# A change to a kernel

A Trainium2 kernel in Tile. Each change is traced through the code before it is run; then its result is given, and at the end why.

## The inputs

From the reference program:

~~~python
D_MODEL = 1024
BATCH = 1
SEQ = 256
DEPTH = 2
N_MIXERS = 2
N_CONV_LAYERS = (DEPTH + 1) // 2
N_ATTN_LAYERS = DEPTH // 2
N_HEADS = 16
HEAD_DIM = D_MODEL // N_HEADS
MOBA_BLOCK = 256
MOBA_TOP_K = 3
Q_CHUNK = 64
CONV_WIDTH = 31
D_FF = 4 * D_MODEL
N_MOD = 6
EPS = 1e-6
kernel_name = "hybrid_conv_moba_adaln_trunk"
_drawn_inputs = setup_inputs
def setup_inputs(seed: int = 0) -> dict:
    key = jax.random.key(seed)
    ks = iter(jax.random.split(key, 32))
    nrm = lambda shape, s: jax.random.normal(next(ks), shape, jnp.float32) * s
    D = D_MODEL
    return {
        "x": nrm((BATCH, SEQ, D), 1.0),
        "c": nrm((BATCH, D), 1.0),
        "ada_w": nrm((DEPTH, D, N_MOD * D), 0.5 * D ** -0.5),
        "ada_b": nrm((DEPTH, N_MOD * D), 0.02),
        "mix_norm_g": 1.0 + nrm((DEPTH, D), 0.1),
        "mlp_norm_g": 1.0 + nrm((DEPTH, D), 0.1),
        "conv_w_in": nrm((N_CONV_LAYERS, D, 2 * D), D ** -0.5),
        "conv_b_in": nrm((N_CONV_LAYERS, 2 * D), 0.02),
        "conv_dw": nrm((N_CONV_LAYERS, CONV_WIDTH, D), CONV_WIDTH ** -0.5),
        "conv_dw_b": nrm((N_CONV_LAYERS, D), 0.02),
        "conv_ln_g": 1.0 + nrm((N_CONV_LAYERS, D), 0.1),
        "conv_ln_b": nrm((N_CONV_LAYERS, D), 0.02),
        "conv_w_out": nrm((N_CONV_LAYERS, D, D), D ** -0.5),
        "conv_b_out": nrm((N_CONV_LAYERS, D), 0.02),
        "attn_w_qkv": nrm((N_ATTN_LAYERS, D, 3 * D), D ** -0.5),
        "attn_q_norm_g": 1.0 + nrm((N_ATTN_LAYERS, HEAD_DIM), 0.1),
        "attn_k_norm_g": 1.0 + nrm((N_ATTN_LAYERS, HEAD_DIM), 0.1),
        "attn_w_o": nrm((N_ATTN_LAYERS, D, D), D ** -0.5),
        "mlp_w1": nrm((DEPTH, D, D_FF), D ** -0.5),
        "mlp_w2": nrm((DEPTH, D_FF, D), D_FF ** -0.5),
    }
def setup_inputs(seed=0):
    import zlib
    import numpy as np
    out = dict(_drawn_inputs(seed))
    spreads = {}
    factors = {'conv_b_in': 8.0,
     'conv_dw_b': 7.632,
     'conv_ln_b': 8.0,
     'conv_b_out': 8.0,
     'attn_q_norm_g': 8.0,
     'attn_k_norm_g': 6.435}
    for name, (base, spread) in spreads.items():
        noise = np.random.default_rng([zlib.crc32(name.encode()), seed]).standard_normal(out[name].shape)
        drawn = base * np.exp(spread * noise) if base else spread * noise
        out[name] = __import__('jax').numpy.asarray(drawn.astype(out[name].dtype))
    for name, factor in factors.items():
        out[name] = (out[name] * factor).astype(out[name].dtype)
    return out
~~~

## The kernel

This version passes the check below. Parts that the changes do not touch are left out, as marked.

~~~python
from contextlib import ExitStack
import concourse.bass as bass
import concourse.tile as tile
from concourse import mybir
from concourse.masks import make_identity
from concourse._compat import with_exitstack
F32 = mybir.dt.float32
F32R = mybir.dt.float32r
I32 = mybir.dt.int32
AF = mybir.ActivationFunctionType
OP = mybir.AluOpType
AX = mybir.AxisListType
P = 128
S = 256
D = 1024
KT = D // P
FF = 4096
H = 16
DH = 64
TAPS = 31
EPS = 1e-6
NE = S + 2
PE_CONV = (2, 3, 4, 5, 6, 7)
DVE_CONV = (0, 1)
@with_exitstack
def trunk(ctx, tc, x, c, ada_w, ada_b, mix_g, mlp_g, w_in, b_in, dw, dw_b, ln_g, ln_b, w_out, b_out,
# ... lines 27 to 30 left out
    const = ctx.enter_context(tc.tile_pool(name="const", bufs=1))
    wp = ctx.enter_context(tc.tile_pool(name="wp", bufs=3))
    work = ctx.enter_context(tc.tile_pool(name="work", bufs=3))
    small = ctx.enter_context(tc.tile_pool(name="small", bufs=4))
    mmp = ctx.enter_context(tc.tile_pool(name="mmp", bufs=4, space=bass.MemoryType.PSUM))
    axp = ctx.enter_context(tc.tile_pool(name="axp", bufs=3, space=bass.MemoryType.PSUM))
    dram = ctx.enter_context(tc.tile_pool(name="dram", bufs=6, space=bass.MemoryType.DRAM))
    def aux(name):
        return axp.tile([P, 512], F32, name=name, tag="ax")
    def held(name):
        return axp.tile([P, 512], F32, name=name, tag="a1", bufs=1)
    def mm_bank(name):
        return mmp.tile([P, 512], F32, name=name, tag="mm")
    clock = [0]
    later = []
    behind = []
    def at(d, f):
        later.append((clock[0] + d, f))
    def tick():
        clock[0] += 1
        due = [x for x in later if x[0] <= clock[0]]
        later[:] = [x for x in later if x[0] > clock[0]]
        for _, f in sorted(due, key=lambda x: x[0]):
            f()
    def drain():
        while later:
            tick()
    def aside(n):
        for _ in range(min(n, len(behind))):
            behind.pop(0)()
    cctx = ExitStack()
    cp = cctx.enter_context(tc.tile_pool(name="conv", bufs=1))
    sp = cctx.enter_context(tc.tile_pool(name="start", bufs=1))
    kctx = ExitStack()
    kp_ = kctx.enter_context(tc.tile_pool(name="keep", bufs=4))
    ident = const.tile([P, P], F32, name="ident")
    make_identity(nc, ident)
    VEC, cols, box = {}, {}, {}
    def v128(ap):
        return ap.rearrange("l (n p) -> (l n) p", p=P)
    def stage(name, parts, eng):
        rows = sp.tile([P, P], F32, name=name + "r")
        at_ = 0
        for nm, ap, n in parts:
            if ap.shape[-1] == P:
                eng.dma_start(rows[at_:at_ + n, :], ap)
            else:
                for h in range(2):
                    eng.dma_start(rows[at_:at_ + 1, h * DH:(h + 1) * DH], ap)
            VEC[nm] = (name, at_)
            at_ += n
        return rows[:at_]
    def stage_t(name, rows):
        n = rows.shape[0]
        ps = aux("vt")
        pe.transpose(ps[:, :n], rows, ident[:n, :n])
        cols[name] = const.tile([P, n], F32, name=name)
        dve.tensor_copy(cols[name], ps[:, :n])
    def warm_up(n):
        ps = aux("wu")
        for _ in range(n):
            pe.matmul(ps[:, :P], ident, ident, start=True, stop=True)
    def V(name, i=0, n=1):
        t, at_ = VEC[name]
        return cols[t][:, at_ + i:at_ + i + n]
    rows_a = stage("va", [("c", v128(c), 8)], sy)
    xt = sp.tile([P, 2 * 1152], F32, name="xt", tag="xt")[:, :2 * D].rearrange("p (t d) -> p t d", t=2)
    sc0 = wp.tile([P, 2048], F32, name="raw", bufs=5)
    sy.dma_start(sc0, ada_w[0, :, D:D + 256].rearrange("(k p) n -> p k n", p=P))
    for t in range(2):
        sy.dma_start(xt[:, t], x[0, t * P:(t + 1) * P, :])
    warm = small.tile([P, 1], F32, name="warm")
    dve.memset(warm, 0.0)
    act.activation(warm, warm, AF.Sigmoid)
    rows_b = stage("vb", [("mix", v128(mix_g), 16), ("adab", v128(ada_b), 96)], act)
    cond = const.tile([P, KT, 32], F32, name="cond")
    dve.memset(cond, 0.0)
    stage_t("va", rows_a)
    csig = small.tile([P, KT], F32, name="csig")
    act.activation(csig, V("c", 0, KT), AF.Sigmoid)
    dve.tensor_mul(cond[:, :, 0], V("c", 0, KT), csig)
    warm_up(8)
    stage_t("vb", rows_b)
    warm_up(0)
    ones2 = const.tile([P, P], F32, name="ones2")
    pool.memset(ones2, 1.0 / S)
    ones1 = const.tile([P, 1], F32, name="ones1")
    pool.memset(ones1, 1.0)
    onesD = const.tile([P, 1], F32, name="onesD")
    pool.memset(onesD, 1.0 / D)
    hsel = const.tile([P, 32], F32, name="hsel")
# ... lines 122 to 124 left out
    xT = const.tile([P, KT, S], F32, name="xT")
    xh = const.tile([P, KT, NE], F32R, name="xh")
    xl = const.tile([P, KT, NE], F32R, name="xl")
    pool.memset(xh[:, :, S:].bitcast(F32), 0.0)
    pool.memset(xl[:, :, S:].bitcast(F32), 0.0)
    rs_ext = const.tile([P, NE], F32, name="rs_ext")
    pool.memset(rs_ext, 1.0)
    mod = const.tile([P, 2, 6, KT], F32, name="mod")
    gm = const.tile([P, 2, 2, KT], F32, name="gm")
    ones32 = const.tile([P, 32], F32, name="ones32")
    pool.memset(ones32, 1.0)
    sel4 = const.tile([P, 4], F32, name="sel4")
    sel = const.tile([P, 32], F32, name="sel")
    pool.tensor_copy(sel4, ident[:, 0:P:32])
    def rsqrt(v, n):
        y = small.tile([P, 16], F32, name="rsq_y", tag="rsq_y")[:, :n]
        t = small.tile([P, 16], F32, name="rsq_t", tag="rsq_t")[:, :n]
        i = small.tile([P, 16], I32, name="rsq_i", tag="rsq_i")[:, :n]
        dve.tensor_scalar(i, v.bitcast(I32), 1, None, op0=OP.logical_shift_right)
        dve.tensor_scalar(y.bitcast(I32), i, -1.0, float(0x5F3759DF), op0=OP.mult, op1=OP.add)
        for _ in range(3):
            dve.tensor_mul(t, y, y)
            dve.scalar_tensor_tensor(t, t, -0.5, v, op0=OP.mult, op1=OP.mult)
            dve.scalar_tensor_tensor(y, t, 1.5, y, op0=OP.add, op1=OP.mult)
        return y
    def raw():
        return wp.tile([P, 2048], F32, name="raw", bufs=5)
    def load(src, into=None):
        r = raw() if into is None else into
        box["load"] = sy.dma_start(r, src).ins
        return r
    def split(r, pool_kt=3, parts=1):
        wh = wp.tile([P, 2048], F32R, name="wh")
        wl = wp.tile([P, 2048], F32R, name="wl")
        n = 2048 // parts
        for a in range(0, 2048, n):
            act.copy(wh[:, a:a + n], r[:, a:a + n])
            m = a + n - 256 * pool_kt
            if m > a:
                dve.tensor_sub(wl[:, a:m], r[:, a:m], wh[:, a:m].bitcast(F32))
            if pool_kt:
                pool.tensor_tensor(wl[:, m:a + n], r[:, m:a + n], wh[:, m:a + n].bitcast(F32), op=OP.subtract)
        return wh, wl
    def kmajor(src):
        return src.rearrange("(k p) n -> p k n", p=P)
    def mm3(ps, wh, wl, ah, al, start, stop, **kw):
        pe.matmul(ps, wh, ah, start=start, stop=False, **kw)
        pe.matmul(ps, wh, al, start=False, stop=False, **kw)
        pe.matmul(ps, wl, ah, start=False, stop=stop, **kw)
        tick()
    def ada_store(l, v, i0, n, ps):
        m = mod[:, l, v, i0:i0 + n]
        b = V("adab", 48 * l + 8 * v + i0, n)
        if len(ps.shape) == 3:
            dve.tensor_add(m.rearrange("p (a b) -> p a b", a=ps.shape[1]), ps,
                           b.rearrange("p (a b) -> p a b", a=ps.shape[1]))
        else:
            dve.tensor_add(m, ps, b)
        if v in (1, 4):
            g = V("mix" if v == 1 else "mlp", 8 * l + i0, n)
            dve.scalar_tensor_tensor(gm[:, l, v // 4, i0:i0 + n], m, 1.0, g, op0=OP.add, op1=OP.mult)
    def ada_q(l, v, q, r):
        r = r.rearrange("p (k n) -> p k n", k=KT)
        ps = aux("ada")
        for k in range(KT):
            g = k % 4
            pe.matmul(ps[32 * g:32 * g + 32, 0:256], cond[:, k, :], r[:, k, :], start=(k < 4), stop=(k >= 4),
                      tile_position=(0, 32 * g), skip_group_check=True)
        rs = work.tile([P, 256], F32, name="ada_s", bufs=2)
        act.copy(rs, ps[:, :256])
        def fin():
            pc = aux("adac")
            for i in range(2):
                pe.matmul(pc[:, i:i + 1], rs[:, i * P:(i + 1) * P], ones1, start=True, stop=True)
            ada_store(l, v, 2 * q, 2, pc[:, :2])
        return fin
    def gemv4(ps, vec32, r, first, last):
        for g in range(4):
            pe.matmul(ps[32 * g:32 * g + 32, 0:256], vec32, r[:, 256 * g:256 * g + 256], start=first, stop=last,
                      tile_position=(0, 32 * g), skip_group_check=True)
    def gemv4_copy(ps):
        rs = work.tile([P, 256], F32, name="ada_s", bufs=2)
        act.copy(rs, ps[:, :256])
        return rs
    def gemv4_cols(rs):
        pc = aux("adac")
        for i in range(2):
            pe.matmul(pc[:, 4 * i:4 * i + 4], rs[:, i * P:(i + 1) * P], sel4, start=True, stop=True)
        return pc[:, :8].rearrange("p (i g) -> p g i", i=2)
    def colsum(vec, put, d=24):
        ps = aux("cs")
        for g in range(4):
            pe.matmul(ps[32 * g:32 * g + 32, 0:256], ones32, vec[:, 256 * g:256 * g + 256], start=True, stop=True,
                      tile_position=(0, 32 * g), skip_group_check=True)
        rs = gemv4_copy(ps)
        at(d, lambda: put(gemv4_cols(rs)))
    ada_ps = {}
    def ada_load(l, v, kp, into=None):
        return load(kmajor(ada_w[l, 2 * kp * P:(2 * kp + 2) * P, v * D:(v + 1) * D]), into)
    def ada_pe(l, v, kp, r, bank=held, js=(0, 1)):
        if kp == 0 and js[0] == 0:
            ada_ps[l, v] = bank("ada")
        for j in js:
            gemv4(ada_ps[l, v], cond[:, 2 * kp + j, :], r[:, 1024 * j:1024 * j + 1024],
                  kp == 0 and j == 0, kp == 3 and j == 1)
        if kp == 3 and js[-1] == 1:
            rs = gemv4_copy(ada_ps[l, v])
            return lambda: ada_store(l, v, 0, KT, gemv4_cols(rs))
    def ada_dve(l, v, kp, d=32, r=None):
        r = ada_load(l, v, kp) if r is None else r
        if kp == 0:
            ada_ps[l, v] = work.tile([P, D], F32, name="ada_a", bufs=2)
        for c0 in (0, 512):
            a = ada_ps[l, v][:, c0:c0 + 512]
            for j in range(2):
                k = 2 * kp + j
                w = r[:, 1024 * j + c0:1024 * j + c0 + 512]
                if k == 0:
                    dve.tensor_scalar(a, w, cond[:, k, 0:1], None, op0=OP.mult)
                else:
                    dve.scalar_tensor_tensor(a, w, cond[:, k, 0:1], a, op0=OP.mult, op1=OP.add)
        def fin():
            colsum(ada_ps[l, v], lambda ps: ada_store(l, v, 0, KT, ps))
        if kp == 3:
            at(d, fin)
    xg = cp.tile([P, 2 * 1152], F32, name="xg")
    xnT = xg[:, :KT * S].rearrange("p (k s) -> p k s", k=KT)
    dq = cp.tile([P, KT, 32], F32, name="dq")
    dwT = cp.tile([P, len(DVE_CONV), TAPS], F32, name="dwT")
    def start_x():
        ins = {}
        for t in range(2):
            for i in range(0, KT, 4):
                ps = aux("xtp")
                for j in range(4):
                    pe.transpose(ps[:, j * P:(j + 1) * P], xt[:, t, (i + j) * P:(i + j + 1) * P], ident)
                ins[i] = (act.copy if i else dve.tensor_copy)(xT[:, i:i + 4, t * P:(t + 1) * P],
                                                              ps.rearrange("p (a b) -> p a b", a=4))
        return ins[0].ins, ins[4].ins
    def token_factors():
        ssq = small.tile([P, 2], F32, name="ssq0")
        for t in range(2):
            act.activation(xg[:, t * D:(t + 1) * D], xt[:, t], AF.Square, accum_out=ssq[:, t:t + 1])
        v0 = small.tile([P, 2], F32, name="v0")
        dve.tensor_scalar(v0, ssq, 1.0 / D, EPS, op0=OP.mult, op1=OP.add)
        r0 = rsqrt(v0, 2)
        def spread():
            ps = aux("r0b")
            for t in range(2):
                pe.transpose(ps[:, t * P:(t + 1) * P], r0[:, t:t + 1].to_broadcast([P, P]), ident)
            dve.tensor_copy(r0x, ps[:, :S])
            for i in range(KT):
                dve.tensor_mul(xnT[:, i, :], xT[:, i, :], r0x)
        at(36, spread)
    def conv_loads():
        Dr = sp.tile([P, D], F32, name="Dr")
        pool.memset(Dr, 0.0)
        for j in range(4):
            sy.dma_start(Dr[32 * j:32 * j + (8 if j < 3 else 7), :], dw[0, j::4, :])
        dwr = sp.tile([TAPS, len(DVE_CONV), P], F32, name="dwr")
        pool.dma_start(dwr, dw[0].rearrange("t (i p) -> t i p", p=P)[:, :len(DVE_CONV), :])
        return Dr, dwr
    def conv_consts(Dr, dwr):
        T = work.tile([P, D], F32, name="Tq", tag="ada_a", bufs=2)
        dve.transpose(T, Dr)
        dve.tensor_copy(dq.rearrange("p a (g q) -> p (a g) q", g=4), T.rearrange("p (n q) -> p n q", q=32)[:, :, :8])
        ps = aux("dwp")
        for i in DVE_CONV:
            pe.transpose(ps[:, TAPS * i:TAPS * (i + 1)], dwr[:, i, :], ident[:TAPS, :TAPS])
        n = len(DVE_CONV)
        dve.tensor_copy(dwT.rearrange("p a b -> p (a b)"), ps[:, :n * TAPS])
    UT, last_sg = {}, []
    def glu(i, psa, psg, ba, bg):
        sg = cp.tile([P, S], F32, name="sg", bufs=3)
        act.activation(sg, psg, AF.Sigmoid, bias=bg)
        last_sg[:] = [sg]
        if i == 5:
            UT[i] = box["vp"].tile([P, 288], F32, name="u5")
        else:
            UT[i] = cp.tile([P, 288], F32, **({"name": "u", "bufs": 3} if i in PE_CONV else {"name": f"u{i}"}))
        pool.memset(UT[i][:, 0:TAPS - 1], 0.0)
        dve.scalar_tensor_tensor(UT[i][:, TAPS - 1:TAPS - 1 + S], psa, ba, sg, op0=OP.add, op1=OP.mult)
        if i in PE_CONV:
            pool.memset(UT[i][:, TAPS - 1 + S:], 0.0)
    GW = {}
    def conv_rep(i):
        n = PE_CONV.index(i)
        if n in (0, 4):
            box["G"] = sp.tile([P, 2 * 1152], F32, name="G2", tag="xt")
        G = (xg if n in (2, 3) else box["G"])[:, 1152 * (n % 2):1152 * (n % 2 + 1)].rearrange("p (g x) -> p g x", g=4)
        W = work.tile([P, D], F32, name="W", tag="ada_a", bufs=2).rearrange("p (g q m) -> p g q m", g=4, q=8)
        pool.tensor_tensor(W, dq[:, i].rearrange("p (g q) -> p g q", g=4)[:, :, :, None].to_broadcast([P, 4, 8, 32]),
                           sel[:, None, None, :].to_broadcast([P, 4, 8, 32]), op=OP.mult)
        for g in range(4):
            ps = aux("rep")
            for r in range(4):
                pe.matmul(ps[32 * r:32 * r + 32, :284], ident[:, 32 * g:32 * g + 32], UT[i][:, r:r + 284],
                          start=True, stop=True, tile_position=(0, 32 * r), skip_group_check=True)
            (act.copy if g % 2 else dve.tensor_copy)(G[:, g, :284], ps[:, :284])
        GW[i] = G, W
    def conv_mm(i, taps, centre=None):
        G, W = GW[i]
        ps = mm_bank("cv")
        for q in range(8):
            for g in range(4):
                pe.matmul(ps[32 * g:32 * g + 32, :S], W[:, g, q, :], G[:, g, 4 * q:4 * q + S],
                          start=(q == 0), stop=(q == 7), tile_position=(0, 32 * g))
        if centre is None:
            act.activation(vT[i], ps[:, :S], AF.Identity, bias=V("dw_b", i))
        else:
            dve.scalar_tensor_tensor(vT[i], ps[:, :S], V("dw_b", i), centre, op0=OP.add, op1=OP.subtract)
            about(i)
        aside(taps)
    def conv_tap(i, t):
        u, v = UT[i], vT[i]
        if t == 0:
            dve.tensor_scalar(v, u[:, 0:S], dwT[:, i, 0:1], V("dw_b", i), op0=OP.mult, op1=OP.add)
        else:
            dve.scalar_tensor_tensor(v, u[:, t:t + S], dwT[:, i, t:t + 1], v, op0=OP.mult, op1=OP.add)
    def load_q(v, q):
        return load(kmajor(ada_w[0, :, v * D + q * 256:v * D + (q + 1) * 256]))
    def load_in(kp, hf):
        r = kp_.tile([P, 2048], F32, name="keep") if hf == 0 else raw()
        for j in range(2):
            sy.dma_start(r[:, 1024 * j:1024 * j + 1024].rearrange("p (a n) -> p a n", a=2),
                         w_in[0, (2 * kp + j) * P:(2 * kp + j + 1) * P, :].rearrange("p (a n) -> p a n", a=2)
                         [:, :, 512 * hf:512 * hf + 512])
        return r
    r0x = sp.tile([P, S], F32, name="r0x")
    def put_h1(i):
        g = gm[:, 0, 0, i:i + 1]
        a = act.activation(xh[:, i, :S], xT[:, i, :], AF.Copy, scale=g)
        b = dve.scalar_tensor_tensor(xl[:, i, :S], xT[:, i, :], g, xh[:, i, :S].bitcast(F32), op0=OP.mult, op1=OP.subtract)
        return a.ins, b.ins
    def put_h2(i):
        h = sp.tile([P, S], F32, name="h", bufs=2)
        act.activation(h, xnT[:, i, :], AF.Identity, bias=mod[:, 0, 0, i:i + 1], scale=gm[:, 0, 0, i:i + 1])
        act.copy(xh[:, i, :S], h)
        dve.tensor_sub(xl[:, i, :S], h, xh[:, i, :S].bitcast(F32))
    def in_mm(kp, wh, wl, outs):
        ns = (0, 4, 1, 5, 2, 6, 3, 7)
        order = [(n, j) for n in ns for j in range(2)] if kp == 3 else [(n, j) for j in range(2) for n in ns]
        for m, (n, j) in enumerate(order):
            i = 2 * kp + j
            o = 1024 * j + n * P
            mm3(outs[n], wh[:, o:o + P], wl[:, o:o + P], xh[:, i, :S], xl[:, i, :S],
                start=(i == 0 and n % 2 == 0), stop=(i == KT - 1), skip_group_check=True)
            if m % 2 == 1:
                aside(1)
    banks = [mm_bank("ci") for _ in range(4)]
    half = [b[:, j * S:(j + 1) * S] for b in banks for j in range(2)]
    rq = {(1, 0): sc0}
    keep = [load_in(0, 0)]
    fin = ada_q(0, 1, 0, rq[1, 0])
    x_ins = start_x()
    fin()
    for i in range(2):
        x_last = put_h1(i)
    pool.tensor_tensor(sel, ident[:, 0:32], ident[:, 32:64], op=OP.add)
    pool.tensor_tensor(sel, sel, ident[:, 64:96], op=OP.add)
    pool.tensor_tensor(sel, sel, ident[:, 96:128], op=OP.add)
    def scale_h(q):
        fin = ada_q(0, 1, q, rq[1, q])
        def go():
            fin()
            for i in (2 * q, 2 * q + 1):
                put_h1(i)
        at(3, go)
    def share(q):
        if q == 0:
            box["sh"] = held("sh")
        for k in (2 * q, 2 * q + 1):
            gemv4(box["sh"], mod[:, 0, 0, k:k + 1].to_broadcast([P, 32]), keep[q][:, 1024 * (k % 2):1024 * (k % 2) + 1024],
                  k == 0, k == KT - 1)
    def shift_h(q):
        fin = ada_q(0, 0, q, rq[0, q])
        def go():
            fin()
            for i in (2 * q, 2 * q + 1):
                put_h2(i)
            at(6, lambda: share(q))
        at(3, go)
    lw = None
    for kp in range(4):
        if kp < 3:
            rq[1, kp + 1] = load_q(1, kp + 1)
            keep.append(load_in(kp + 1, 0))
        else:
            for q in range(3):
                rq[0, q] = load_q(0, q)
            r_h1 = load_in(0, 1)
            rq[0, 3] = load_q(0, 3)
        with tc.issue_after(x_ins[0]), tc.issue_after(x_ins[1]):
            wh, wl = split(keep[kp], 0 if kp < 2 else 3, 2 if kp < 2 else 1)
        if kp < 3:
            at(4, lambda: scale_h(kp + 1))
        else:
            at(4, lambda: shift_h(0))
            at(14, lambda: shift_h(1))
        in_mm(kp, wh, wl, half)
        if kp == 0:
            with tc.issue_after(x_last[0]), tc.issue_after(x_last[1]):
                token_factors()
            rows_c = stage("vc", [("b_in", v128(b_in), 16), ("dw_b", v128(dw_b), 8), ("ln_g", v128(ln_g), 8),
                                  ("ln_b", v128(ln_b), 8), ("b_out", v128(b_out), 8), ("mlp", v128(mlp_g), 16),
                                  ("qn", qn_g, 1), ("kn", kn_g, 1)], pool)
            lw = conv_loads()
    w_h1 = split(r_h1, 3, 2)
    ev = sp.tile([P, 2 * 1152], F32, name="ev", tag="xt")[:, :2 * D].rearrange("p (n s) -> p n s", n=8)
    for b in (0, 2, 1, 3):
        dve.tensor_tensor(ev[:, 2 * b:2 * b + 2, :], banks[b].rearrange("p (a s) -> p a s", a=2),
                          r0x[:, None, :].to_broadcast([P, 2, S]), op=OP.mult)
    banks = [mm_bank("ci") for _ in range(4)]
    half2 = [b[:, j * S:(j + 1) * S] for b in banks for j in range(2)]
    stage_t("vc", rows_c)
    bias0 = const.tile([P, 2, 4], F32, name="bias0")
    vT = {}
    ectx = ExitStack()
    r, r3, r_wo01 = {}, [], []
    def w_out_load(kp):
        return load(kmajor(w_out[0, 2 * kp * P:(2 * kp + 2) * P, :]))
    def early():
        return box["ep"].tile([P, 2048], F32, name="early")
    def shares(pc):
        for a in range(2):
            dve.tensor_add(bias0[:, a].rearrange("p (a b) -> p a b", a=2), pc[:, 2 * a:2 * a + 2],
                           V("b_in", 8 * a, 4).rearrange("p (a b) -> p a b", a=2))
        kctx.close()
        vp = box["vp"] = cctx.enter_context(tc.tile_pool(name="convw", bufs=1))
        vt = vp.tile([P, KT, S], F32, name="vT")
        for i in range(KT):
            vT[i] = vt[:, i, :]
        box["ep"] = ectx.enter_context(tc.tile_pool(name="early", bufs=2))
        r_wo01.extend(w_out_load(kp) for kp in range(2))
        r[2, 0] = ada_load(0, 2, 0)
        r3.append(ada_load(0, 3, 0, early()))
        for i in (0, 1, 2, 3):
            glu(i, ev[:, i, :], ev[:, 4 + i, :], bias0[:, 0, i:i + 1], bias0[:, 1, i:i + 1])
        behind.extend(lambda i=i, t=t: conv_tap(i, t) for i in DVE_CONV for t in range(TAPS))
    at(10, lambda: shift_h(2))
    at(20, lambda: shift_h(3))
    def shares_sum():
        rs = gemv4_copy(box["sh"])
        at(3, lambda: shares(gemv4_cols(rs)))
        at(22, lambda: conv_rep(2))
        at(27, lambda: conv_rep(3))
    at(31, shares_sum)
    for kp in range(4):
        wh, wl = w_h1
        if kp < 3:
            w_h1 = split(load_in(kp + 1, 1), 4, 2)
        in_mm(kp, wh, wl, half2)
        if kp == 0:
            conv_consts(*lw)
    for i in range(4, 8):
        glu(i, half2[i - 4], half2[i], V("b_in", i), V("b_in", 8 + i))
    act.activation(warm, last_sg[0][:, 0:1], AF.Silu)
    wo = [split(t, 5) for t in r_wo01]
    r[2, 1] = ada_load(0, 2, 1)
    fin = {}
    def ada0(v, kp, js=(0, 1)):
        fin[v] = ada_pe(0, v, kp, r[v, kp], js=js)
    vp = box["vp"]
    m0 = vp.tile([P, S], F32, name="m0")
    order = (2, 3, 0, 1, 4, 5, 6, 7)
    lnsq = {}
    def about(i):
        lnsq[i] = vp.tile([P, S], F32, name="sq", bufs=4)
        act.activation(lnsq[i], vT[i], AF.Square)
    def sums(n):
        for z, i in enumerate(order[n:n + 2]):
            for g, src in ((2 * z, vT[i]), (2 * z + 1, lnsq[i])):
                pe.matmul(vps[32 * g:32 * g + 32, :S], ones32, src, start=(n == 0), stop=(n == 6),
                          tile_position=(0, 32 * g), skip_group_check=True)
    for kp in (2, 3):
        r[2, kp] = ada_load(0, 2, kp)
    r3.append(ada_load(0, 3, 1, early()))
    conv_mm(2, 4)
    conv_rep(4)
    conv_mm(3, 4)
    conv_rep(5)
    mps = aux("mean")
    for n in range(2):
        pe.matmul(mps[:, :S], ones2, vT[order[n]], start=(n == 0), stop=(n == 1))
    act.copy(m0, mps[:, :S])
    for kp in range(4):
        r[4, kp] = ada_load(0, 4, kp)
    conv_mm(4, 8, m0)
    conv_rep(6)
    for i in (2, 3):
        dve.tensor_sub(vT[i], vT[i], m0)
        about(i)
    conv_mm(5, 12, m0)
    conv_rep(7)
    aside(100)
    for i in (0, 1):
        b = dve.tensor_sub(vT[i], vT[i], m0)
        about(i)
    with tc.issue_after(b.ins):
        for kp in range(2):
            ada_dve(0, 3, kp, r=r3[kp])
    conv_mm(6, 0, m0)
    for kp in range(3):
        ada0(2, kp)
    vps = mm_bank("var")
    sums(0)
    sums(4)
    conv_mm(7, 0, m0)
    sums(2)
    ada0(2, 3, (0,))
    sums(6)
    rs = gemv4_copy(vps)
    ada0(2, 3, (1,))
    pc = aux("lnc")
    for t in range(2):
        pe.matmul(pc[:, 4 * t:4 * t + 4], rs[:, t * P:(t + 1) * P], sel4, start=True, stop=True)
    ada0(4, 0)
    ada0(4, 1)
    pc = pc[:, :8].rearrange("p (t z m) -> p t z m", t=2, z=2)
    vv = small.tile([P, 2, 2], F32, name="vv")
    dve.tensor_copy(vv, pc[:, :, 0, :])
    dve.tensor_add(vv, vv, pc[:, :, 1, :])
    mean, var = small.tile([P, 2], F32, name="mean"), small.tile([P, 2], F32, name="lnv")
    dve.tensor_scalar(mean, vv[:, :, 0], 1.0 / D, None, op0=OP.mult)
    dve.tensor_scalar(var, vv[:, :, 1], 1.0 / D, EPS, op0=OP.mult, op1=OP.add)
    m2 = small.tile([P, 2], F32, name="m2")
    dve.tensor_mul(m2, mean, mean)
    dve.tensor_sub(var, var, m2)
    rl = rsqrt(var, 2)
    mps = aux("mps")
    for t in range(2):
        pe.transpose(mps[:, t * P:(t + 1) * P], mean[:, t:t + 1].to_broadcast([P, P]), ident)
    mb = vp.tile([P, S], F32, name="mb")
    act.copy(mb, mps[:, :S])
    ada0(4, 2)
    fin[2]()
    rps = aux("rps")
    for t in range(2):
        pe.transpose(rps[:, t * P:(t + 1) * P], rl[:, t:t + 1].to_broadcast([P, P]), ident)
    ada0(4, 3)
    at(2, fin[4])
    ectx.close()
    lp = cctx.enter_context(tc.tile_pool(name="lnout", bufs=1))
    yh = lp.tile([P, KT, S], F32R, name="yh")
    yl = lp.tile([P, KT, S], F32R, name="yl")
    ysplit = {}
    for i in range(KT):
        pool.tensor_tensor(vT[i], vT[i], mb, op=OP.subtract)
        dve.tensor_mul(vT[i], vT[i], rps[:, :S])
        y = vp.tile([P, S], F32, name="sq", bufs=4)
        act.activation(yh[:, i, :], vT[i], AF.Silu, bias=V("ln_b", i), scale=V("ln_g", i))
        act.activation(y, vT[i], AF.Silu, bias=V("ln_b", i), scale=V("ln_g", i))
        ysplit[i] = dve.tensor_sub(yl[:, i, :], y, yh[:, i, :].bitcast(F32))
    act.activation(warm, y[:, 0:1], AF.Exp)
    gqk = const.tile([P, 1], F32, name="gqk")
    dve.scalar_tensor_tensor(gqk, V("qn"), DH ** -0.5, V("kn"), op0=OP.mult, op1=OP.mult)
    def residual_bias():
        gb = small.tile([P, KT], F32, name="gb")
        dve.tensor_mul(gb, mod[:, 0, 2, :], V("b_out", 0, 8))
        for i in range(KT):
            dve.tensor_scalar(xT[:, i, :], xT[:, i, :], gb[:, i:i + 1], None, op0=OP.add)
    at(16, residual_bias)
    wo.append(split(w_out_load(2), 5))
    r3 += [ada_load(0, 3, kp) for kp in (2, 3)]
    for kp in (2, 3):
        with tc.issue_after(ysplit[2 * kp - 4].ins):
            ada_dve(0, 3, kp, 33, r=r3[kp])
    def norm_prep(l, m, i, acc):
        if i == 0:
            act.activation(acc, xT[:, i, :], AF.Square)
        else:
            q = work.tile([P, S], F32, name="nsq")
            act.activation(q, xT[:, i, :], AF.Square)
            (pool if i < 6 else dve).tensor_tensor(acc, acc, q, op=OP.add)
        g = gm[:, l, m, i:i + 1]
        act.activation(xh[:, i, :S], xT[:, i, :], AF.Copy, scale=g)
        dve.scalar_tensor_tensor(xl[:, i, :S], xT[:, i, :], g, xh[:, i, :S].bitcast(F32), op0=OP.mult, op1=OP.subtract)
    def norm_shift(l, v):
        sh = mod[:, l, v, :]
        act.copy(xh[:, :, S], sh)
        dve.tensor_sub(xl[:, :, S], sh, xh[:, :, S].bitcast(F32))
    def norm_scale(acc):
        box = []
        def sums():
            ps = aux("nss")
            for t in range(2):
                pe.matmul(ps[:, t:t + 1], acc[:, t * P:(t + 1) * P], onesD, start=True, stop=True)
            v = small.tile([P, 2], F32, name="nv")
            dve.tensor_scalar(v, ps[:, :2], EPS, None, op0=OP.add)
            box.append(rsqrt(v, 2))
        def spread():
            ps = aux("nrs")
            for t in range(2):
                pe.transpose(ps[:, t * P:(t + 1) * P], box[0][:, t:t + 1].to_broadcast([P, P]), ident)
            dve.tensor_copy(rs_ext[:, :S], ps[:, :S])
        at(17, sums)
        at(36, spread)
    def kouter(src, ah, al, gate, l, m, ready=()):
        banks = [mm_bank("ko") for _ in range(4)]
        o8 = [b[:, j * S:(j + 1) * S] for b in banks for j in range(2)]
        for kp in range(4):
            wh, wl = ready[kp] if kp < len(ready) else split(load(kmajor(src[2 * kp * P:(2 * kp + 2) * P, :])))
            if kp == 3:
                drain()
            nj = [(n, j) for j in range(2) for n in range(8)] if kp < 3 else [(n, j) for n in range(8) for j in range(2)]
            for n, j in nj:
                i = 2 * kp + j
                o = 1024 * j + n * P
                if i == 0:
                    pe.matmul(o8[n], wh[:, o:o + P], ah[:, i, :], start=(n % 2 == 0), stop=False, skip_group_check=True)
                    pe.matmul(o8[n], wl[:, o:o + P], ah[:, i, :], start=False, stop=False, skip_group_check=True)
                    continue
                if i == 1 and n == 0:
                    for q in range(8):
                        pe.matmul(o8[q], wh[:, q * P:(q + 1) * P], al[:, 0, :], start=False, stop=False,
                                  skip_group_check=True)
                        tick()
                mm3(o8[n], wh[:, o:o + P], wl[:, o:o + P], ah[:, i, :], al[:, i, :],
                    start=False, stop=(i == KT - 1), skip_group_check=True)
        acc = work.tile([P, S], F32, name="acc", bufs=2)
# ... lines 645 to 651 left out
    def evict(ps, t):
        dve.tensor_mul(t, ps[:, :NE], rs_ext)
    def six(splits, name, finish):
# ... lines 655 to 658 left out
        for k, f in kf:
            o = 256 * k + P * (f % 2)
            wh, wl = w[f // 2]
            mm3(ps[f][:, :NE], wh[:, o:o + P], wl[:, o:o + P], xh[:, k, :], xl[:, k, :],
                start=(k == 0), stop=(k == KT - 1))
        wh, wl = splits(2)
        for j in range(2):
            ps.append((held, aux)[j](name))
            for k in range(KT):
                o = 256 * k + P * j
                mm3(ps[4 + j][:, :NE], wh[:, o:o + P], wl[:, o:o + P], xh[:, k, :], xl[:, k, :],
                    start=(k == 0), stop=(k == KT - 1))
        for f in range(6):
            finish(ps[f], f)
    def mlp(l, slots):
        def fill():
            for f in slots.pop(0) if slots else ():
                f()
        with tc.tile_pool(name=f"mlp{l}", bufs=1) as mp:
            sh = mp.tile([P, FF // P, S], F32R, name="sh")
            sl = mp.tile([P, FF // P, S], F32R, name="sl")
            def finish(ps, f):
                t = mp.tile([P, NE], F32, name="tx", bufs=3)
                evict(ps, t)
                s = mp.tile([P, S], F32, name="s2", bufs=4)
                act.activation(s, t[:, :S], AF.Relu, bias=t[:, S:S + 1])
                act.activation(sh[:, f, :], s, AF.Square)
                act.activation(s, s, AF.Square)
                dve.tensor_sub(sl[:, f, :], s, sh[:, f, :].bitcast(F32))
            def w1_split(b):
                return split(load(kmajor(w1[l, :, b * 256:(b + 1) * 256])), (4 if b < 3 else 1) if l == 0 else (4 if b < 3 else 0), 2)
            six(w1_split, "m1", finish)
            for _ in range(3):
                fill()
            for b in range(3, FF // 256):
                wh, wl = w1_split(b)
                for j in range(2):
                    f = 2 * b + j
                    ps = mm_bank("m1")
                    for k in range(KT):
                        o = 256 * k + P * j
                        mm3(ps[:, :NE], wh[:, o:o + P], wl[:, o:o + P], xh[:, k, :], xl[:, k, :],
                            start=(k == 0), stop=(k == KT - 1))
                    finish(ps, f)
                fill()
            def put_out(n):
                po = aux("ot")
                for t in range(2):
                    pe.transpose(po[:, t * P:(t + 1) * P], xT[:, n, t * P:(t + 1) * P], ident)
                o = mp.tile([P, S], F32, name="ot", bufs=2)
                act.copy(o, po[:, :S])
                sy.dma_start(out[0, :, n * P:(n + 1) * P].rearrange("(t p) n -> p t n", p=P),
                             o.rearrange("p (t n) -> p t n", t=2))
            if l == 0:
                acc = work.tile([P, S], F32, name="acc", bufs=2)
            for b in range(D // 256):
                ps = [mm_bank("m2") for _ in range(2)]
                for kc in range(4):
                    wh, wl = split(load(kmajor(w2[l, kc * D:(kc + 1) * D, b * 256:(b + 1) * 256])), 1 if l == 0 else 0, 2)
                    for j in range(2):
                        for k in range(KT):
                            o = 256 * k + P * j
                            kk = kc * KT + k
                            mm3(ps[j][:, :S], wh[:, o:o + P], wl[:, o:o + P], sh[:, kk, :], sl[:, kk, :],
                                start=(kk == 0), stop=(kk == FF // P - 1))
                        if kc < 3:
# ... lines 725 to 730 left out
                        else:
                            at(12, lambda n=n: put_out(n))
                    fill()
            if l == 0:
# ... lines 735 to 739 left out
    slots = [[] for _ in range(32)]
    for half, vs in enumerate(seq):
        fs = [lambda l=l, v=v, q=q: ada_dve(l, v, q) for l, v in vs for q in range(4)]
        for n, f in enumerate(fs):
            slots[(1 if half == 0 else 15) + n * 15 // len(fs)].append(f)
    mlp(0, slots)
    with tc.tile_pool(name="attn", bufs=1) as ap:
        dist = ap.tile([P, 384], F32, name="dist")
# ... lines 748 to 753 left out
        slopes = ap.tile([P, H], F32, name="slopes")
        for h in range(H):
            pool.memset(slopes[:, h:h + 1], 2.0 ** (-8.0 * (h + 1) / H))
        oh = ap.tile([P, KT, S], F32R, name="oh")
        ol = ap.tile([P, KT, S], F32R, name="ol")
        qt = (slice(0, 128), slice(128, 384))
        class Heads:
            def __init__(self, b):
                self.b, self.tx, self.p, self.pT = b, {}, {}, {}
            def plan(self, t):
                ts = (2, 5, 11, 24, 26, (30, 40), (52, 70), (60, 78)) if self.b < 3 else (1, 11, 15, 27, 24, (31, 38), (47, 55), (55, 63))
                at(t + ts[0], self.squares)
                at(t + ts[1], self.stats)
                at(t + ts[2], self.norms)
                at(t + ts[3], self.keys)
                at(t + ts[4], self.values)
                for j in range(2):
                    at(t + ts[5][j], lambda j=j: self.scores(j))
                    at(t + ts[6][j], lambda j=j: self.turn(j))
                    at(t + ts[7][j], lambda j=j: self.product(j))
            def squares(self):
                tx = self.tx
                self.q = [ap.tile([P, S], F32, name="q", bufs=4) for _ in range(2)]
                self.k = [ap.tile([P, S], F32, name="k", bufs=4) for _ in range(2)]
                self.sq = {}
                for z, dst in ((0, self.q), (1, self.k)):
                    for j in range(2):
                        t = tx[z, j]
                        sq = self.sq[2 * z + j] = ap.tile([P, S], F32, name="asq", bufs=4)
                        act.activation(sq, t[:, :S], AF.Square, bias=t[:, S:S + 1])
                        dve.tensor_scalar(dst[j], t[:, :S], t[:, S:S + 1], None, op0=OP.add)
            def stats(self):
                st = aux("st")
                for g in range(4):
                    pe.matmul(st[32 * g:32 * g + 32, :S], hsel, self.sq[g], start=True, stop=True,
                              tile_position=(0, 32 * g), skip_group_check=True)
                self.sr = ap.tile([P, S], F32, name="sr", bufs=2)
                act.copy(self.sr, st[:, :S])
            def norms(self):
                st = aux("stt")
                for tt in range(2):
                    pe.transpose(st[:, tt * P:(tt + 1) * P], self.sr[:, tt * P:(tt + 1) * P], ident)
                vs = small.tile([P, 16], F32, name="vs")
                dve.tensor_scalar(vs.rearrange("p (g t h) -> p t g h", g=4, t=2),
                                  st[:, :S].rearrange("p (t g h) -> p t g h", t=2, g=4)[:, :, :, 0:2], EPS, None,
                                  op0=OP.add)
                self.r = rsqrt(vs, 16)
                self.rb = ap.tile([P, 8, DH], F32, name="rb", bufs=2)
                dve.tensor_copy(self.rb, self.r[:, 8:16, None].to_broadcast([P, 8, DH]))
            def values(self):
                pvt = aux("pvt")
                for j in range(2):
                    t = self.tx[2, j]
                    v = ap.tile([P, S], F32, name="v", bufs=4)
                    act.activation(v, t[:, :S], AF.Identity, bias=t[:, S:S + 1])
                    for tt in range(2):
                        pe.transpose(pvt[:, (2 * j + tt) * P:(2 * j + tt + 1) * P], v[:, tt * P:(tt + 1) * P], ident)
                self.vt = ap.tile([P, 4, P], F32, name="vt", bufs=2)
                act.copy(self.vt.rearrange("p a b -> p (a b)"), pvt)
            def keys(self):
                kb = aux("kb")
                for n in range(4):
                    pe.transpose(kb[:, n * P:(n + 1) * P], self.rb[:, 2 * n:2 * n + 2, :].rearrange("p a b -> p (a b)"),
                                 ident)
                for j in range(2):
                    dve.scalar_tensor_tensor(self.k[j], self.k[j], gqk, kb[:, j * S:(j + 1) * S],
                                             op0=OP.mult, op1=OP.mult)
            def scores(self, j):
                hd = 4 * self.b + 2 * j
                bias = ap.tile([P, 2, 384], F32, name="bias", bufs=2)
# ... lines 824 to 830 left out
                p = self.p[j] = ap.tile([P, 2, 384], F32, name="p", bufs=2)
                mx = small.tile([P, 4], F32, name="mx")
                sm = small.tile([P, 4], F32, name="sm")
# ... lines 834 to 850 left out
            def turn(self, j):
                self.pT[j] = ap.tile([P, 2, 384], F32, name="pT", bufs=2)
                for h in range(2):
                    pt = aux("pt")
                    for n in range(3):
                        pe.transpose(pt[:, n * P:(n + 1) * P], self.p[j][:, h, n * P:(n + 1) * P], ident)
                    act.copy(self.pT[j][:, h], pt[:, :384])
            def product(self, j):
                ps = aux("po")[:, :S]
                for n in range(2):
                    for h in range(2):
                        hs = slice(h * DH, (h + 1) * DH)
                        pT = self.pT[j][:, h, 0:256] if n == 0 else self.pT[j][:, h, 256:384]
                        pe.matmul(ps[hs, n * P:], self.vt[:, 2 * j + n, hs], pT, start=(n == 0),
                                  stop=(n == 1), skip_group_check=True)
                i = 2 * self.b + j
                act.copy(oh[:, i, :], ps)
                dve.tensor_sub(ol[:, i, :], ps, oh[:, i, :].bitcast(F32))
        for b in range(4):
            hb = Heads(b)
            def take(ps, n):
                t = hb.tx[n // 2, n % 2] = ap.tile([P, NE], F32, name="tqkv", bufs=8)
                evict(ps, t)
            def qkv_split(z):
                return split(load(kmajor(w_qkv[0, :, z * D + b * 256:z * D + (b + 1) * 256])), 5)
            if b == 0:
                six(qkv_split, "qkv", take)
                hb.plan(0)
            for z in range(3 if b == 0 else 0, 3):
                wh, wl = qkv_split(z)
                if z == 2:
                    hb.plan(7 if b < 3 else 0)
                for j in range(2):
                    ps = mm_bank("qkv")
                    for k in range(KT):
                        o = 256 * k + P * j
                        mm3(ps[:, :NE], wh[:, o:o + P], wl[:, o:o + P], xh[:, k, :], xl[:, k, :],
                            start=(k == 0), stop=(k == KT - 1))
                    take(ps, 2 * z + j)
        kouter(w_o[0], oh, ol, mod[:, 1, 2, :], 1, 1)
    mlp(1, [[]] * 9 + [[lambda q=q: ada_dve(1, 5, q)] for q in range(4)])
_INS = ["x", "c", "ada_w", "ada_b", "mix_norm_g", "mlp_norm_g", "conv_w_in", "conv_b_in", "conv_dw", "conv_dw_b",
        "conv_ln_g", "conv_ln_b", "conv_w_out", "conv_b_out", "attn_w_qkv", "attn_q_norm_g", "attn_k_norm_g",
        "attn_w_o", "mlp_w1", "mlp_w2"]
_OUTS = [((1, 256, 1024), "float32")]
def kernel(**inputs):
# ... lines 897 to 901 left out
    for name in _INS:
        a = np.ascontiguousarray(inputs[name])
        arrays[f"in_{name}_dram"] = a
        args.append(nc.dram_tensor(f"in_{name}_dram", a.shape, mybir.dt.from_np(a.dtype), kind="ExternalInput").ap())
    for i, (shape, dtype) in enumerate(_OUTS):
        args.append(nc.dram_tensor(f"out_{i}_dram", shape, mybir.dt.from_np(np.dtype(dtype)), kind="ExternalOutput").ap())
    with tile.TileContext(nc) as tc:
        trunk(tc, *args)
    r = run_bass_kernel_spmd(nc, [arrays], core_ids=[0])
    return r.results[0]["out_0_dram"]
~~~

## The check

Each version is built for the chip and then run in the instruction-level simulator with its race detector on. The run must end, and the outputs must be finite and agree with the reference within bounds. A version can fail by a data race, a semaphore race, a deadlock, NaN or inf, wrong values, a read of memory that it has not written, or a refusal by the build. The simulator fills memory that was never written with NaN and refuses most reads of bytes that still belong to an earlier tile. Tile gives a tile its slot at its first write; tiles of one tag take their slots in the order in which the code first writes them, while other ready work may be reordered; a deadlock over slots is found when the kernel is built. The race detector takes semaphore waits and drains, with what follows from them, as order. Queue order serves between TensorE's matmuls and transposes, except in the row-tile case below; on another engine it does not order a compute instruction's write after an earlier compute instruction's read, whatever the distance. It also counts as data races, when nothing orders them, two engines on one PSUM bank and 32-partition quadrant, reads included; two matmuls from different row tiles of one tiling mode into one bank and quadrant; and two Pool instructions in which different Q7 cores both read or both write the same 16 partitions, the cores being counted from each operand's start partition. A wait on an engine's compute instruction covers its earlier compute instructions. Most reads of SBUF or PSUM bytes last written under another tensor's name are refused, padding included.

## Change 1, to the kernel above

~~~diff
--- before.py
+++ after.py
@@ -306,24 +306,26 @@
         dve.scalar_tensor_tensor(UT[i][:, TAPS - 1:TAPS - 1 + S], psa, ba, sg, op0=OP.add, op1=OP.mult)
         if i in PE_CONV:
             pool.memset(UT[i][:, TAPS - 1 + S:], 0.0)
-    GW = {}
-    def conv_rep(i):
-        n = PE_CONV.index(i)
-        if n in (0, 4):
-            box["G"] = sp.tile([P, 2 * 1152], F32, name="G2", tag="xt")
-        G = (xg if n in (2, 3) else box["G"])[:, 1152 * (n % 2):1152 * (n % 2 + 1)].rearrange("p (g x) -> p g x", g=4)
+    GW, GS = {}, {}
+    def conv_weights(i):
         W = work.tile([P, D], F32, name="W", tag="ada_a", bufs=2).rearrange("p (g q m) -> p g q m", g=4, q=8)
         pool.tensor_tensor(W, dq[:, i].rearrange("p (g q) -> p g q", g=4)[:, :, :, None].to_broadcast([P, 4, 8, 32]),
                            sel[:, None, None, :].to_broadcast([P, 4, 8, 32]), op=OP.mult)
-        for g in range(4):
+        GW[i] = W
+    def conv_rep(i, g0):
+        n = PE_CONV.index(i)
+        if n in (0, 4) and g0 == 0:
+            box["G"] = sp.tile([P, 2 * 1152], F32, name="G2", tag="xt")
+        G = (xg if n in (2, 3) else box["G"])[:, 1152 * (n % 2):1152 * (n % 2 + 1)].rearrange("p (g x) -> p g x", g=4)
+        for g in (g0, g0 + 1):
             ps = aux("rep")
             for r in range(4):
                 pe.matmul(ps[32 * r:32 * r + 32, :284], ident[:, 32 * g:32 * g + 32], UT[i][:, r:r + 284],
                           start=True, stop=True, tile_position=(0, 32 * r), skip_group_check=True)
             (act.copy if g % 2 else dve.tensor_copy)(G[:, g, :284], ps[:, :284])
-        GW[i] = G, W
+        GS[i] = G
     def conv_mm(i, taps, centre=None):
-        G, W = GW[i]
+        G, W = GS[i], GW[i]
         ps = mm_bank("cv")
         for q in range(8):
             for g in range(4):
@@ -378,6 +380,7 @@
     fin = ada_q(0, 1, 0, rq[1, 0])
     x_ins = start_x()
     fin()
+    warm_up(6)
     for i in range(2):
         x_last = put_h1(i)
     pool.tensor_tensor(sel, ident[:, 0:32], ident[:, 32:64], op=OP.add)
@@ -402,9 +405,11 @@
             fin()
             for i in (2 * q, 2 * q + 1):
                 put_h2(i)
-            at(6, lambda: share(q))
+            at(3, lambda: share(q))
         at(3, go)
     lw = None
+    with tc.issue_after(x_ins[0]), tc.issue_after(x_ins[1]):
+        w_h1 = {0: split(keep[0], 0, 2)}
     for kp in range(4):
         if kp < 3:
             rq[1, kp + 1] = load_q(1, kp + 1)
@@ -414,17 +419,18 @@
                 rq[0, q] = load_q(0, q)
             r_h1 = load_in(0, 1)
             rq[0, 3] = load_q(0, 3)
-        with tc.issue_after(x_ins[0]), tc.issue_after(x_ins[1]):
-            wh, wl = split(keep[kp], 0 if kp < 2 else 3, 2 if kp < 2 else 1)
-        if kp < 3:
-            at(4, lambda: scale_h(kp + 1))
-        else:
-            at(4, lambda: shift_h(0))
-            at(14, lambda: shift_h(1))
-        in_mm(kp, wh, wl, half)
+        wh, wl = w_h1[kp]
         if kp == 0:
             with tc.issue_after(x_last[0]), tc.issue_after(x_last[1]):
                 token_factors()
+        if kp < 3:
+            w_h1[kp + 1] = split(keep[kp + 1], 0 if kp == 0 else 3, 2 if kp == 0 else 1)
+            at(4, lambda: scale_h(kp + 1))
+        else:
+            for q in range(4):
+                at(2 + 4 * q, lambda q=q: shift_h(q))
+        in_mm(kp, wh, wl, half)
+        if kp == 0:
             rows_c = stage("vc", [("b_in", v128(b_in), 16), ("dw_b", v128(dw_b), 8), ("ln_g", v128(ln_g), 8),
                                   ("ln_b", v128(ln_b), 8), ("b_out", v128(b_out), 8), ("mlp", v128(mlp_g), 16),
                                   ("qn", qn_g, 1), ("kn", kn_g, 1)], pool)
@@ -440,7 +446,7 @@
     bias0 = const.tile([P, 2, 4], F32, name="bias0")
     vT = {}
     ectx = ExitStack()
-    r, r3, r_wo01 = {}, [], []
+    r, r_wo01 = {}, []
     def w_out_load(kp):
         return load(kmajor(w_out[0, 2 * kp * P:(2 * kp + 2) * P, :]))
     def early():
@@ -457,30 +463,30 @@
         box["ep"] = ectx.enter_context(tc.tile_pool(name="early", bufs=2))
         r_wo01.extend(w_out_load(kp) for kp in range(2))
         r[2, 0] = ada_load(0, 2, 0)
-        r3.append(ada_load(0, 3, 0, early()))
+        r[2, 1] = ada_load(0, 2, 1)
+        for kp in range(2):
+            r[3, kp] = ada_load(0, 3, kp, early())
         for i in (0, 1, 2, 3):
             glu(i, ev[:, i, :], ev[:, 4 + i, :], bias0[:, 0, i:i + 1], bias0[:, 1, i:i + 1])
         behind.extend(lambda i=i, t=t: conv_tap(i, t) for i in DVE_CONV for t in range(TAPS))
-    at(10, lambda: shift_h(2))
-    at(20, lambda: shift_h(3))
     def shares_sum():
         rs = gemv4_copy(box["sh"])
         at(3, lambda: shares(gemv4_cols(rs)))
-        at(22, lambda: conv_rep(2))
-        at(27, lambda: conv_rep(3))
-    at(31, shares_sum)
+        for i in (2, 3):
+            conv_weights(i)
+            for h in range(2):
+                at(8 * i + 4 * h, lambda i=i, h=h: conv_rep(i, 2 * h))
+    conv_consts(*lw)
+    at(7, shares_sum)
     for kp in range(4):
         wh, wl = w_h1
         if kp < 3:
             w_h1 = split(load_in(kp + 1, 1), 4, 2)
         in_mm(kp, wh, wl, half2)
-        if kp == 0:
-            conv_consts(*lw)
     for i in range(4, 8):
         glu(i, half2[i - 4], half2[i], V("b_in", i), V("b_in", 8 + i))
     act.activation(warm, last_sg[0][:, 0:1], AF.Silu)
     wo = [split(t, 5) for t in r_wo01]
-    r[2, 1] = ada_load(0, 2, 1)
     fin = {}
     def ada0(v, kp, js=(0, 1)):
         fin[v] = ada_pe(0, v, kp, r[v, kp], js=js)
@@ -498,48 +504,56 @@
                           tile_position=(0, 32 * g), skip_group_check=True)
     for kp in (2, 3):
         r[2, kp] = ada_load(0, 2, kp)
-    r3.append(ada_load(0, 3, 1, early()))
+    for kp in range(4):
+        r[4, kp] = ada_load(0, 4, kp)
+    for kp in (2, 3):
+        r[3, kp] = ada_load(0, 3, kp)
     conv_mm(2, 4)
-    conv_rep(4)
     conv_mm(3, 4)
-    conv_rep(5)
+    conv_weights(4)
+    conv_rep(4, 0)
+    conv_rep(4, 2)
+    ada0(2, 0)
+    ada0(2, 1)
+    conv_weights(5)
+    conv_rep(5, 0)
+    conv_rep(5, 2)
     mps = aux("mean")
     for n in range(2):
         pe.matmul(mps[:, :S], ones2, vT[order[n]], start=(n == 0), stop=(n == 1))
     act.copy(m0, mps[:, :S])
-    for kp in range(4):
-        r[4, kp] = ada_load(0, 4, kp)
-    conv_mm(4, 8, m0)
-    conv_rep(6)
+    conv_mm(4, 6, m0)
+    conv_weights(6)
+    conv_rep(6, 0)
+    conv_rep(6, 2)
     for i in (2, 3):
         dve.tensor_sub(vT[i], vT[i], m0)
         about(i)
-    conv_mm(5, 12, m0)
-    conv_rep(7)
+    ada0(2, 2)
+    ada0(2, 3)
+    conv_mm(5, 8, m0)
+    conv_weights(7)
+    conv_rep(7, 0)
+    conv_rep(7, 2)
     aside(100)
     for i in (0, 1):
-        b = dve.tensor_sub(vT[i], vT[i], m0)
+        dve.tensor_sub(vT[i], vT[i], m0)
         about(i)
-    with tc.issue_after(b.ins):
-        for kp in range(2):
-            ada_dve(0, 3, kp, r=r3[kp])
     conv_mm(6, 0, m0)
-    for kp in range(3):
-        ada0(2, kp)
     vps = mm_bank("var")
     sums(0)
     sums(4)
     conv_mm(7, 0, m0)
     sums(2)
-    ada0(2, 3, (0,))
+    ada0(4, 0)
     sums(6)
     rs = gemv4_copy(vps)
-    ada0(2, 3, (1,))
+    ada0(4, 1)
     pc = aux("lnc")
     for t in range(2):
         pe.matmul(pc[:, 4 * t:4 * t + 4], rs[:, t * P:(t + 1) * P], sel4, start=True, stop=True)
-    ada0(4, 0)
-    ada0(4, 1)
+    ada0(4, 2)
+    ada0(4, 3)
     pc = pc[:, :8].rearrange("p (t z m) -> p t z m", t=2, z=2)
     vv = small.tile([P, 2, 2], F32, name="vv")
     dve.tensor_copy(vv, pc[:, :, 0, :])
@@ -556,13 +570,15 @@
         pe.transpose(mps[:, t * P:(t + 1) * P], mean[:, t:t + 1].to_broadcast([P, P]), ident)
     mb = vp.tile([P, S], F32, name="mb")
     act.copy(mb, mps[:, :S])
-    ada0(4, 2)
+    ada0(3, 0)
     fin[2]()
     rps = aux("rps")
     for t in range(2):
         pe.transpose(rps[:, t * P:(t + 1) * P], rl[:, t:t + 1].to_broadcast([P, P]), ident)
-    ada0(4, 3)
+    for kp in (1, 2, 3):
+        ada0(3, kp)
     at(2, fin[4])
+    at(6, fin[3])
     ectx.close()
     lp = cctx.enter_context(tc.tile_pool(name="lnout", bufs=1))
     yh = lp.tile([P, KT, S], F32R, name="yh")
@@ -585,10 +601,6 @@
             dve.tensor_scalar(xT[:, i, :], xT[:, i, :], gb[:, i:i + 1], None, op0=OP.add)
     at(16, residual_bias)
     wo.append(split(w_out_load(2), 5))
-    r3 += [ada_load(0, 3, kp) for kp in (2, 3)]
-    for kp in (2, 3):
-        with tc.issue_after(ysplit[2 * kp - 4].ins):
-            ada_dve(0, 3, kp, 33, r=r3[kp])
     def norm_prep(l, m, i, acc):
         if i == 0:
             act.activation(acc, xT[:, i, :], AF.Square)
~~~

### Trace

1. Hunks, in order.
- `conv_rep` splits into `conv_weights(i)` (tag `ada_a`, bufs 2) and `conv_rep(i, g0)` (two groups per call; tags `ax`, `xt`, tile `xg`); `conv_mm` reads `GS[i], GW[i]`.
- `warm_up(6)` added: one `ax` bank.
- `share(q)` comes 3 ticks after `go`, not 6.
- First loop: splits run one trip ahead (`wh`, `wl`, bufs 3); `token_factors` moves before `in_mm`; all four `shift_h` are set at kp 3.
- `r3` removed.
- `shares` also loads `r[2,1]` (`raw`, bufs 5) and both `early` tiles; `shares_sum` moves to +7, `conv_consts` before the second loop.
- All remaining ada loads come before `conv_mm(2)`; conv and `ada0` calls reordered; vector 3 moves from `ada_dve` to `ada0` (bank `a1`, tag `ada_s`); `at(6, fin[3])`.
- The last `ada_dve(0, 3, ...)` block removed.

2. The clock. `in_mm` makes 16 `mm3` calls, so 16 ticks; the first loop covers 1 to 64, the second 65 to 128. `spread` fires at 36. `scale_h(kp+1)` fires at 4, 20, 36, inside its own trip, so the late-bound `kp` is right; its `go` at 7, 23, 39. With the clock at 48, `shift_h(q)` fires at 50, 54, 58, 62, `go` at 53, 57, 61, 65, `share` at 56, 60, 64, 68. `shares_sum` fires at 71, `shares` at 74, `conv_rep` at 87, 91 (i=2) and 95, 99 (i=3).

3. Does `put_h2` overwrite `xh`/`xl` that the first pass still reads? Trip kp 3 reads only i = 6, 7 (ticks 49 to 64). `go` for q = 0, 1, 2 writes i = 0 to 5; q = 3 writes 6, 7 at 65, after the last `mm3` of that pass. The second pass reads 0, 1 from 65 and 6, 7 from 113. Input `xnT` is written at 36, before 53. Program order is right on both sides, and Tile draws the waits from it.

4. `box["sh"]`: `share(0)` at 56 starts the group, `share(3)` at 68 stops it, `gemv4_copy` reads at 71. Each `share` reads `mod[:, 0, 0, k]`, stored by `fin()` three ticks earlier. `kctx.close()` at 74 follows the last read of `keep[3]` at 68. `V("b_in")` exists from `stage_t("vc", ...)` at 64.

5. Can `raw` (5 slots) lock up? Write order: #0 `sc0`, #1-3 `rq[1,*]`, #4-6 `rq[0,0..2]`, #7 `r_h1`, #8 `rq[0,3]`, #9 `load_in(1,1)`, #10-11 `w_out`, #12-13 `r[2,0..1]`, #14 `load_in(2,1)` (clock 80), #15 `load_in(3,1)` (clock 96), #16-17 `r[2,2..3]`, #18-21 `r[4,*]`, #22-23 `r[3,2..3]`, #24 `w_out_load(2)`. Tiles #10-13 stay held until after the second loop: four slots. One is left, and #14 and #15 must pass through it in turn. #14 enters once #5-9 are all released: #5, #6, #8 by `ada_q` (traced by 62), #7 and #9 by their splits. #15 enters after the split of #14, traced at 80. No slot is spare, but one is enough provided the splits get their slots.

6. Those splits, tags `wh`/`wl` with 3 slots: w0 and w1 before `in_mm(0)`, w2 at kp 1, w3 at kp 2 takes w0's slot, freed at 16. `r_h1` takes w1's, #9 takes w2's, #14 takes w3's (free at 64), #15 takes `r_h1`'s (free at 80). `wo[0]`, `wo[1]` take those of #9 and #14, `wo[2]` that of #15. Each awaited release is traced before the write that needs it.

7. Later `raw`: `ada0` consumes #12, 13, 16, 17, 18, 19, 20, 21, then the `early` pair, then #22, 23. For the `raw` tiles that is the load order. The slots of #15, #10, #11 free after the loop, so #16-18 enter; #19, #20 follow `ada0(2,0)`, `ada0(2,1)`; #21, #22 follow `ada0(2,2)`, `ada0(2,3)`; #23 follows `ada0(4,0)`. No load waits on a reader that comes after its own reader. `ectx.close()` follows `ada0(3, 1)`, the last read of `early`.

8. `ada_a` (2 slots): `Tq` at 64, released by the copy into `dq`; W2 and W3 at 71 then fill both slots. `conv_weights(4)` follows `conv_mm(2)` and `conv_mm(3)`; W6 follows `conv_mm(4)`, W7 follows `conv_mm(5)`. The accumulator of the removed `ada_dve` no longer competes. `dq` is written by `conv_consts` at 64, seven ticks ahead of its first read.

9. `G`: `if n in (0, 4) and g0 == 0` makes one `G2` per pair. The first is written at 87; `ev` in the single `xt` slot is last read by `glu(0..3)` at 74. The second `G2` (i=6) follows `conv_mm(3)`. Groups 0, 1 and 2, 3 give all four `G[:, g, :284]`; the read ends at 4·7+256 = 284. i = 4, 5 use `xg`, last read as `xnT` at 65. Tag `u` (3 slots): u2, u3, u4, then u6, u7 reuse slots freed at 91 and 99.

10. `a1` (1 slot) and `ada_s` (2 slots). Bank users in order up to `kouter`: `sh`, ada 2, ada 4, ada 3; each is copied out (`sh` at 71, the others at their kp 3) before the next starts. `ada_s`: copy of ada 2 (held until `fin[2]()`), copy of `vps` (freed by the two `lnc` matmuls), copy of ada 4 (takes the `vps` slot; `ada0(4, 3)` follows those matmuls), copy of ada 3 (takes ada 2's slot; `fin[2]()` precedes `ada0(3, 3)`). `ada0(3, 0)` waits for ada 4's copy, whose slot is already free. The chain has no cycle.

11. Accumulation: `gemv4` gives each quadrant `start` at `kp == 0 and j == 0` and `stop` at `kp == 3 and j == 1`. The Trainium skill, "PSUM — Partial Sum Buffer", states that a starting matmul clears bits only in its own bank and quadrants, so the interleaved `rep`, `mean`, `cv` and `var` groups in other banks leave it intact. `fin[2]`, `fin[4]`, `fin[3]` are set by the kp 3 calls before use. Operands are float32 SBUF tiles `cond` and `r`; the `early` tile has the shape of `raw`.

12. Readers of `mod[:, 0, 3]`: `fin[3]` runs 6 ticks into `kouter`, before its `drain()` at kp 3; the old path stored it no earlier than 33+24 ticks. The call of `norm_shift` lies in lines left out. `ada_store(0, 3, 0, KT, ...)` writes all 8 columns.

13. Neighbours. `warm_up(6)` writes its own `ax` tile on row tile 0, unread, released after its last write. `ax` (3 slots): only `rps` is held long, leaving two for `adac`. `conv_weights` runs on Pool with all operands starting at partition 0, so each core keeps its own 16 partitions. The dropped `issue_after` edges are NoSync ordering hints and carried no data wait. `aside(100)` empties the 62 taps before `vT[0]`, `vT[1]` are read. No pool grows.

14. Weighing. No read precedes its write, no group loses its bits, and no load waits on a reader that comes after its own reader. The riskiest new access is `r[2, 1] = ada_load(0, 2, 1)` inside `shares`, which pins four of five `raw` slots; `w_h1 = split(load_in(kp + 1, 1), 4, 2)` frees the fifth each trip and closes it. A slot deadlock found at build is the remaining risk. The version is expected to pass.

Verdict before the run: it passes the check (chance of passing: 85 in 100).

### Result

The version passed the check. It also gave the right result on a Trainium2 chip.

## Why change 1 passed

A near version read memory that it had not written, or went out of bounds:

~~~text
RuntimeError: Attempt to read data for sbuf tensor dq_152 (id: 30) accessed memory that's uninitialized
~~~

From that version to this one:

~~~diff
--- before.py
+++ after.py
@@ -477,4 +477,5 @@
             for h in range(2):
                 at(8 * i + 4 * h, lambda i=i, h=h: conv_rep(i, 2 * h))
+    conv_consts(*lw)
     at(7, shares_sum)
     for kp in range(4):
@@ -483,6 +484,4 @@
             w_h1 = split(load_in(kp + 1, 1), 4, 2)
         in_mm(kp, wh, wl, half2)
-        if kp == 0:
-            conv_consts(*lw)
     for i in range(4, 8):
         glu(i, half2[i - 4], half2[i], V("b_in", i), V("b_in", 8 + i))
~~~

The place most easily broken is the first read of `dq`. The change moves the Pool product `pool.tensor_tensor(W, dq[:, i]...)` into `conv_weights(i)`, which `shares_sum` calls at once for i = 2, 3. The first loop ends at clock 64, so `at(7, shares_sum)` fires at 71. The only writer of `dq` is the `dve.tensor_copy` in `conv_consts`.

The deciding rule comes from the code: a callback is traced at its tick, Tile draws its waits from traced order, and a read traced before the write does not wait for it. In this version `conv_consts(*lw)` stands before `at(7, shares_sum)`, at clock 64, seven ticks ahead of the read.

The near version kept the call under `if kp == 0:` after `in_mm(kp, wh, wl, half2)`, at clock 80, nine ticks after the read. Its message names `dq_152` as uninitialized. It names no instruction; the reader is likely the product in `conv_weights(2)`.

The original kernel has the same late call at 80. There the first read of `dq` lay in `conv_rep(2)`, at 64 + 31 + 22 = 117, which protected it. The near version on a chip: not run.

The trace in hindsight. Step 8 decided it: `dq` written at 64, first read at 71. Step 14 ranked the `raw` slots as the riskiest access; the near version broke at `dq` instead.

Step 7 has one false statement: "The slots of #15, #10, #11 free after the loop". Tile #15 is released by its split, traced at clock 96, inside the loop. The conclusion is unaffected.

The pass settles the open doubt of a slot deadlock with four of five `raw` slots pinned. Step 12 rested on left-out lines, the calls of `kouter` and `norm_shift`; the pass settles that `mod[:, 0, 3]` is stored in time.

To carry over. When a change moves a callback to an earlier tick or lifts an instruction out of a delayed callback, compute the tick of each tile's first read and of its writer, including writers the change did not set out to move, and confirm that the write is traced first.
